# A change to a kernel

A Trainium2 kernel in raw Bass. Each change is traced through the code before it is run; then its result is given, and at the end why.

## The inputs

From the reference program:

~~~python
D_MODEL = 1024
BATCH = 1
SEQ = 256
DEPTH = 2
BRANCH_WIDTH = D_MODEL // 2
N_BRANCH = 3
POOL_WINDOWS = (2, 4, 8, 16)
POOL_GROUPS = len(POOL_WINDOWS)
POOL_WIDTH = BRANCH_WIDTH
POOL_GROUP_DIM = POOL_WIDTH // POOL_GROUPS
DA_HEAD_DIM = 64
DA_WIDTH = BRANCH_WIDTH
DA_HEADS = DA_WIDTH // (2 * DA_HEAD_DIM)
Q_BLOCK = 128
REL_BUCKETS = 32
REL_MAX_DIST = 128
RW_WIDTH = BRANCH_WIDTH
RW_HEAD_DIM = 64
RW_HEADS = RW_WIDTH // RW_HEAD_DIM
DECAY_RANK = 64
ICLR_RANK = 64
GATE_RANK = 128
RW_LOW = 2 * DECAY_RANK + 2 * ICLR_RANK + GATE_RANK
RW_SHIFT_WIDTH = 3 * RW_WIDTH + RW_LOW
RW_SPLITS = [RW_WIDTH, 2 * RW_WIDTH, 3 * RW_WIDTH,
             3 * RW_WIDTH + 2 * DECAY_RANK, 3 * RW_WIDTH + 2 * DECAY_RANK + 2 * ICLR_RANK]
GN_EPS = 64e-5
IN_SPLITS = [POOL_WIDTH, POOL_WIDTH + DA_WIDTH, POOL_WIDTH + 2 * DA_WIDTH,
             POOL_WIDTH + 3 * DA_WIDTH, POOL_WIDTH + 3 * DA_WIDTH + RW_SHIFT_WIDTH]
D_FF = 4 * D_MODEL
LN_EPS = 1e-5
GRID_W = 64
def setup_inputs(seed=0):
    out = dict(first_inputs(seed))
    for name, value in second_inputs(seed + 1).items():
        if name != "x":
            out[name + "_2"] = value
    return out
def setup_inputs(seed=0):
    import zlib
    import numpy as np
    out = dict(_drawn_inputs(seed))
    spreads = {}
    factors = {'ln0_b': 3.689,
     'pool_scale': 8.0,
     'da_lambda': 3.172,
     'da_subln_g': 8.0,
     'rw_w2': 8.0,
     'rw_a0': 8.0,
     'rw_k_k': 8.0,
     'rw_k_a': 8.0,
     'rw_r_k': 2.945,
     'rw_gn_g': 8.0,
     'rw_gn_b': 27.86,
     'b_gate': 8.0,
     'ln1_b': 3.308,
     'ln2_b': 3.36,
     'ada_b_2': 3.361,
     'norm_mix_g_2': 2.691,
     'attn_sinks_2': 64.0,
     'ssm_conv_b_2': 24.165,
     'ssm_D_2': 129.488,
     'ssm_norm_g_2': 3.747,
     'norm_ffn_g_2': 2.74}
    for name, (base, spread) in spreads.items():
        noise = np.random.default_rng([zlib.crc32(name.encode()), seed]).standard_normal(out[name].shape)
        drawn = base * np.exp(spread * noise) if base else spread * noise
        out[name] = __import__('jax').numpy.asarray(drawn.astype(out[name].dtype))
    for name, factor in factors.items():
        out[name] = (out[name] * factor).astype(out[name].dtype)
    return out
~~~

## The kernel

This version passes the check below. Parts that the changes do not touch are left out, as marked.

~~~python
from contextlib import ExitStack
import math
import numpy as np
import concourse.bass as bass
import concourse.mybir as mybir
F32 = mybir.dt.float32
ALU = mybir.AluOpType
ACT = mybir.ActivationFunctionType
AX = mybir.AxisListType
P = 128
T = 256
NT = T // P
D = 1024
KT = D // P
# ... lines 15 to 26 left out
LEVELS = 6
NSLOT = 4
SLAB = 2048
NBANK = 8
HB = 64
C_ID, C_ONE, C_BON, C_MSK, C_LVL, C_SCN, C_POOL, C_IDC, C_SEL = 0, 128, 256, 384, 896, 1664, 2176, 4224, 4288
# ... lines 33 to 40 stand in the diff
POOL_WINDOWS = (2, 4, 8, 16)
EPS2 = 1e-6
NHQ, NKV = 16, 4
QD = NHQ * 64
FF2 = 2816
# ... lines 46 to 48 left out
SH = 32
# ... lines 50 to 58 left out
def build(nc, io):
    with ExitStack() as ctx:
        MEM = ctx.enter_context(nc.sbuf_tensor("MEM", [P, 53200], F32))
        PS = ctx.enter_context(nc.psum_tensor("PS", [P, NBANK, 512], F32))
        sems = {}
        def S(name):
            if name not in sems:
                sems[name] = ctx.enter_context(nc.semaphore(name))
            return sems[name]
        cursor = [0]
        def mem(*shape, at=None):
            n = int(np.prod(shape))
            if at is None:
                at = cursor[0]
                cursor[0] += n
            assert at + n <= 53200, (at, n)
            ap = MEM[:, at:at + n]
            if len(shape) == 2:
                ap = ap.rearrange("p (a b) -> p a b", b=shape[1])
            elif len(shape) == 3:
                ap = ap.rearrange("p (a b c) -> p a b c", b=shape[1], c=shape[2])
            elif len(shape) == 4:
                ap = ap.rearrange("p (a b c d) -> p a b c d", b=shape[1], c=shape[2], d=shape[3])
            elif len(shape) == 5:
                ap = ap.rearrange("p (a b c d e) -> p a b c d e", b=shape[1], c=shape[2], d=shape[3], e=shape[4])
            return ap
        RING = mem(NSLOT, SLAB)
        CST = mem(5248)
        XTOK = mem(NT, D)
        XT = mem(KT, T)
# ... lines 89 to 94 stand in the diff
        GTE = mem(KT, T, at=cursor[0] - 2 * D)
        MRG = mem(KT, T)
        YA = mem(4, T)
        YB = mem(4, T)
        keep = cursor[0]
# ... lines 100 to 105 left out
        part = cursor[0]
# ... lines 107 to 117 left out
        ZT = mem(NZ, T + 2, at=part)
        SIG = mem(2, 4, T, at=part)
        CS = mem(2, 4, T, at=part + 2048)
        ZS = mem(NZ, T, at=part + 4096)
        KKT = mem(4, T, at=part + 7936)
# ... lines 123 to 129 stand in the diff
        UC = [mem(4, HB, at=part + GRP * i + 2560) for i in range(2)]
        UT = [mem(4, HB, at=part + GRP * i + 2816) for i in range(2)]
        UM = [mem(2, 4, HB, at=part + GRP * i + 3072) for i in range(2)]
        BKT = [mem(4, P, at=part + GRP * i + 4096) for i in range(2)]
        RH = [mem(4, 64, at=part + GRP * i + 4608) for i in range(2)]
        SA = [mem(4, 64, at=part + GRP * i + 4864) for i in range(2)]
        ST = mem(2, 4, 64, at=part + 2 * GRP)
        OH = mem(512, at=part)
        BV = mem(1024, at=part + 1024)
        FLIP = mem(P, at=part + 512)
        RB = mem(4, at=part + 700)
        BRAW = mem(NH1, NT, T, at=part + 2048)
# ... lines 142 to 156 left out
        QF = mem(8, 2 * T, at=R2B + 8192)
        KF = mem(2, 2 * T, at=R2B + 12288)
# ... lines 159 to 220 left out
        ident = CST[:, C_ID:C_ID + P]
# ... lines 222 to 252 left out
        tiles_in = {}
        n_read = {"act": 0, "dve": 0}
        eaten = {"act": 0, "dve": 0}
        def filled(eng, by, key):
            n, who, rv, bank = prods[key]
            assert who == by, key
            eaten[by] += 1
            assert eaten[by] == rv, ("consumed out of order", key, eaten[by], rv)
            eng.wait_ge(S("bank_filled"), n + 1)
            return PS[:, bank, :]
        def peek(eng, key):
            n, who, rv, bank = prods[key]
            eng.wait_ge(S("bank_filled"), n + 1)
            return PS[:, bank, :]
        def bank_of(key):
            return PS[:, prods[key][3], :]
        def emptied(eng, key):
            n, who, rv, bank = prods[key]
            eng.wait_ge(S("bank_read_by_" + who), rv)
# ... lines 272 to 280 left out
        DOWN_BANKS = ("p1", "p6", "p7", "p5", "p4", "p2", "p3")
# ... lines 282 to 293 left out
        def _(pe):
            held, spin = {}, [0, NBANK]
            def bank_for(key, b=None):
                if b is None:
                    b = spin[0] % spin[1]
                    spin[0] += 1
                if b in held:
                    emptied(pe, held[b])
                held[b] = key
                return b
            def numbered(key, by, b):
                assert key not in prods, key
                n_read[by] += 1
                prods[key] = (len(hist), by, n_read[by], b)
                hist.append(key)
# ... lines 309 to 312 left out
            def done(ins):
                ins.then_inc(S("bank_filled"), 1)
# ... lines 315 to 319 left out
            def close_slab(after=None):
                slabs[-1][3] = after or ("bank_filled", len(hist))
# ... lines 322 to 325 left out
            def channels(w, c0, cols, keys, by):
                W = a_slab(w, c0, cols)
                for c, key in enumerate(keys):
                    bank = take(key, by[c])
                    for k in range(KT):
                        ins = pe.matmul(bank[:, 0:T], W[:, k, c * P:(c + 1) * P], XT[:, k, :], start=k == 0, stop=k == KT - 1)
                    done(ins)
                close_slab()
            def tokens(w, c0, keys, by):
                W = a_slab(w, c0)
                for t, key in enumerate(keys):
                    bank = take(key, by)
                    for k in range(KT):
# ... lines 339 to 345 stand in the diff
                    for t in range(nt):
                        if half and t and turn is not None:
                            early = turn_banks(turn, 0) if turn != 3 + 2 * DEPTH else normed_banks(0)
                        banks.append(take(keyf(half, t), "dve"))
                    for s, k0 in enumerate(range(0, nk, 4)):
                        n = min(4, nk - k0)
                        if between and s < ADA_DOWN:
                            ada_slab()
                        W = b_slab(w, k0, 512 * half, n)
                        last = k0 + n == nk
                        if by_token and half and nk - 4 <= k0 + n < nk:
                            m = nk - k0 - n
# ... lines 358 to 456 left out
            for l in range(DEPTH):
                n0 = 2 * l
                W = [a_slab(w_in[l], 256 * s) for s in range(2)]
# ... lines 460 to 546 left out
                turn_o(1)
                turn_p(3)
                z_slab(5)
                attend(3)
                turn_o(2)
# ... lines 552 to 591 stand in the diff
                    yield from branch_tiles(0, YA)
                    yield from gate_tiles(1)
                    emptied(pe, ("yb", l, NH1 - 1))
                    yield from branch_tiles(1, YB)
                    yield from gate_tiles(2)
                gate_run = gate_work()
                def fill(tiles):
                    while tiles:
                        tiles -= next(gate_run)
                def slot(pair, name):
                    tiles_in[l, pair, name] = sum(next(gate_run) for _ in range(FILL_SLOT[name][pair]))
# ... lines 603 to 636 left out
                def scores(g, part):
                    d, c, wave, inst = instances(g)
                    pe.wait_ge(S("rwkv_scaled"), 2 * l + 2)
                    banks = [take((("sl", "sk")[part], l, g, half), "dve") for half in range(2)]
                    for j in range(2):
                        for half in range(2):
                            i, ct, pb, h = inst[2 * j + half]
                            rhs = KR[pb:pb + 64, d, ct, c, :, :].rearrange("p a b -> p (a b)")
                            ins = pe.matmul(banks[half][:, 256 * j:256 * j + 256], BK[pb:pb + 64, d, ct, c, part, :], rhs, start=True, stop=True)
                            if j == 1:
                                done(ins)
                def keys_turned(g):
                    d, c, wave, inst = instances(g)
                    bank = take(("bkt", l, g), "act")
                    for j in range(2):
                        for b in range(2):
                            ins = pe.transpose(bank[:, (2 * j + b) * P:(2 * j + b + 1) * P], BK[:, d, inst[2 * j][1], c, b, :], ident)
                    done(ins)
                def keys_flipped(g):
                    i2 = g % 2
                    emptied(pe, ("sl", l, g, 1))
# ... lines 658 to 664 stand in the diff
                    banks = [take(key, by) for key in keys]
                    for i in range(4):
                        for g, bank in zip(gs, banks):
                            for o in halves:
                                to = HB - o if g % 2 else o
                                ins = pe.matmul(bank[to:to + HB, i * HB:(i + 1) * HB], left(g)[o:o + HB, i, :], right(g)[o:o + HB, i, :], start=True, stop=True)
                            if i == 3:
                                done(ins)
                def level_z(gs, m):
                    for g in gs:
                        pe.wait_ge(S("level_masked"), 2 * (LEVELS - 1) * (4 * l + g // 2) + 2 * (m - 1) + g % 2 + 1)
                        if m == 1:
                            pe.wait_ge(S("inverse_begun"), 8 * l + g + 1)
                        else:
                            emptied(pe, ("dx", l, g, m - 1))
                    four_blocks(gs, [("Z", l, g, m) for g in gs], "act", lambda g: UM[g % 2][:, m % 2, :, :], lambda g: UC[g % 2])
                def level_x(gs, m):
                    for g in gs:
                        emptied(pe, ("Z", l, g, m))
                        if m > 1:
# ... lines 685 to 690 stand in the diff
                        emptied(pe, ("dxt", l, g, LEVELS - 1))
                    banks = [take(("W", l, g), "act") for g in gs]
# ... lines 693 to 699 stand in the diff
                def cross_right(gs):
                    for g in gs:
                        emptied(pe, ("W", l, g))
                    banks = [take(("XO", l, g), "act") for g in gs]
                    for i in range(4):
# ... lines 705 to 711 stand in the diff
                def right_side(g):
                    i2 = g % 2
                    d, c, wave, inst = instances(g)
                    emptied(pe, ("sk", l, g, 1))
                    if wave == 1:
                        emptied(pe, ("st", l, g - 4))
                    banks = [take(("rh", l, g, half), "act") for half in range(2)]
                    o = [banks[i % 2][:, (i // 2) * 64:(i // 2 + 1) * 64] for i in range(4)]
                    for half in range(2):
                        for i, ct, pb, h in inst[half::2]:
                            ins = pe.matmul(o[i], AK[i2][:, i, 0:P], VTK[:, c, 64 * h:64 * h + 64], start=i < 2, stop=wave == 0 and i >= 2)
                        if wave == 0:
                            done(ins)
                    if wave == 1:
                        for i, ct, pb, h in inst:
                            ins = pe.matmul(o[i], KR[pb:pb + 64, d, ct, c, 0, :], ST[pb:pb + 64, d, ct, :], start=False, stop=i >= 2)
                            if i >= 2:
                                done(ins)
                def solve(g):
                    i2 = g % 2
                    emptied(pe, ("XO", l, g))
# ... lines 733 to 739 stand in the diff
                    d, c, wave, inst = instances(g)
                    emptied(pe, ("sa", l, g))
                    if wave == 0:
                        bank = take(("st", l, g), "dve")
                        for i, ct, pb, h in inst:
                            o = bank[pb:pb + 64, (i // 2) * 64:(i // 2) * 64 + 64]
                            pe.matmul(o, BKT[i2][:, 2 * (i // 2), pb:pb + 64], SA[i2][:, i, :], start=True, stop=False)
                            ins = pe.matmul(o, BKT[i2][:, 2 * (i // 2) + 1, pb:pb + 64], VTK[:, c, 64 * h:64 * h + 64], start=False, stop=True)
                        done(ins)
# ... lines 749 to 782 stand in the diff
                    cross_right(gs)
                    slot(pair, "XO")
                    for g in gs:
                        solve(g)
                    slot(pair, "sa")
                    for g in gs:
                        outputs(g)
                fill(FILL_IN_PAIRS - sum(v for (ll, _, _), v in tiles_in.items() if ll == l))
                spin[:] = [0, NBANK]
# ... lines 792 to 807 left out
                W = []
                for s in range(2):
                    W.append(a_slab(w_up[l], 256 * s))
                banks = [take(("up", l, f), "act") for f in range(4)]
# ... lines 812 to 847 left out
            def channels2(w, c0, cols, keys, by, lo=0, hi=2 * T):
                W = a_slab(w, c0, cols)
# ... lines 850 to 856 left out
            def seven_products(w, c0, l, kind, s):
# ... lines 858 to 860 left out
                W = a_slab(w, c0)
# ... lines 862 to 876 left out
                def x_summed(step):
                    if n in firsts:
                        pe.wait_ge(S("x_summed"), 3 * firsts.index(n) + step)
# ... lines 880 to 892 left out
            def down_sevens(w):
                x, y = slice(0, T), slice(T, 2 * T)
                for half in range(2):
                    mine = [i for i in range(len(DOWN7)) if DOWN7[i][0] == half]
                    for group in [[i] for i in mine[:-2]] + [mine[-2:]]:
# ... lines 898 to 903 left out
                        if DOWN7[group[0]][1] == 0:
                            banks = {name: take((name, half), "act" if name == "p1" else "dve") for name in DOWN_BANKS}
                        pe.wait_ge(S("hid2_done"), (k0 + n) // 2)
                        for name in DOWN_BANKS:
                            if name == "p6":
                                pe.wait_ge(S("down_summed"), group[-1] + 1)
                            for t in range(NT):
                                for i in group:
                                    W = Ws[i]
# ... lines 913 to 935 left out
            def down_narrow(w):
# ... lines 937 to 939 left out
                for half in range(2):
                    mine = [i for i in range(len(NARROW)) if NARROW[i][0] == half]
                    for group in [[i] for i in mine[:-2]] + [mine[-2:]]:
# ... lines 943 to 948 left out
                        if NARROW[group[0]][1] == 0:
                            banks = [take(("n", j, half), "dve" if j else "act") for j in range(6)]
                        pe.wait_ge(S("hid2_done"), NF2 // 2 + (k0 + n) // 2)
                        for name in ("p1", "p6", "p7", "p5", "p4", "p2", "p3") if last else ("p1", "p2", "p3", "p6", "p7", "p5", "p4"):
# ... lines 953 to 955 left out
                            for i in group:
                                W = Ws[i]
# ... lines 958 to 979 left out
            def gate_by_tile(l):
                later = normed_banks(1)
                rows = [take(("gr", 3, 0, half), "act") for half in range(2)]
                W = a_slab(io["ffn_gate"][l], 0)
                banks = [take(("fg", l, c), "act") for c in range(2)]
                def part(c, t):
# ... lines 986 to 1018 left out
            W = a_slab(io["w_qkv"], QD + 256)
# ... lines 1020 to 1031 left out
            def rotated(s):
                pe.wait_ge(S("const2_loaded"), 80)
                pe.wait_ge(S("qk_joined"), (s + 1) % 5 + 1)
                for c in range(2 * s, 2 * s + 2):
                    src = KF[:, c - 8, 0:T] if c >= 8 else QF[:, c, 0:T]
# ... lines 1037 to 1085 left out
            W = a_slab(io["w_qkv"], QD + 256)
# ... lines 1087 to 1205 left out
            for g in range(NG + 1):
                if g < NG:
                    W = a_slab(w, O_XS + 256 * g)
# ... lines 1209 to 1216 left out
                if g >= 1:
                    W = a_slab(w, 256 * (g - 1))
# ... lines 1219 to 1233 left out
        def _(act):
# ... lines 1235 to 1242 left out
            def copy(key, out, view=lambda b: b, func=ACT.Copy, **kw):
                b = filled(act, "act", key)
                act.activation(out, view(b), func, **kw).then_inc(S("bank_read_by_act"), 1)
# ... lines 1246 to 1287 left out
            for l in range(DEPTH):
# ... lines 1289 to 1392 left out
                def fill(tiles):
                    for _ in range(tiles):
                        next(gate_run)
# ... lines 1396 to 1400 left out
                    act.activation(BK[:, d, :, :, 0, :], lay(CS[:, d, :, :]), ACT.Exp, scale=KAPPA).then_inc(S("decay_exp"), 1)
                    act.activation(BK[:, d, :, :, 1, :], lay(CS[:, d, :, :]), ACT.Exp, scale=KAPPA).then_inc(S("decay_exp"), 1)
                fill(FILL_LORA)
                for t in range(NT):
# ... lines 1405 to 1427 stand in the diff
                        q = HB - HB * (g % 2)
                        copy(("W", l, g), flat(ZI[g % 2][q:q + HB, :, :]), lambda b: b[q:q + HB, 0:256])
# ... lines 1430 to 1436 stand in the diff
                        copy(("sa", l, g), flat(SA[g % 2][:, :, :]), lambda b: b[:, 0:256])
                    slot("sa")
                fill(FILL_IN_PAIRS - sum(v for (ll, _, _), v in tiles_in.items() if ll == l))
                fill(FILL_MEAN)
                root(2 * l + 2)
                fill(FILL_VAR)
                for t in range(NT):
                    turned(2 * l + 1, t)
                for f in range(DFF // P):
                    copy(("up", l, f), HID[:, f, :], lambda b: b[:, 0:T], ACT.Relu)
# ... lines 1447 to 1610 left out
            def load_sums(g):
                src = bass.AP(tensor=io["cum_dram"].tensor, offset=4 * g * T, ap=[[0, P], [SH * T, 2], [1, 4 * T]])
                act.dma_start(CFR[:, g % 2, :, :].rearrange("p (d h) n -> p d (h n)", d=2), src).then_inc(S(f"group_sums{g % 2}"), 16)
            def load_exps(g):
                if g >= 2:
                    act.wait_ge(S("efr_used"), g - 1)
                for hh in range(2):
                    for d in range(2):
                        src = bass.AP(tensor=io["ecf_dram"].tensor, offset=(SH * d + 4 * g + hh) * T, ap=[[0, 64], [2 * T, 2], [1, T]])
                        act.dma_start(EFR[64 * hh:64 * hh + 64, g % 2, d, :, :], src).then_inc(S(f"group_exps{g % 2}"), 16)
# ... lines 1621 to 1683 left out
        def _(dve):
# ... lines 1685 to 1689 left out
            def read(ins):
                ins.then_inc(S("bank_read_by_dve"), 1)
# ... lines 1692 to 1702 left out
            def settle():
                dve.wait_ge(S("bank_read_by_dve"), eaten["dve"])
# ... lines 1705 to 1751 left out
            def ada_sums(n):
                dve.wait_ge(S("c_silu"), 1)
                for _ in range(n):
# ... lines 1755 to 1759 left out
                    W = RING[:, s % NSLOT, :].rearrange("p (k n) -> p k n", k=4)
# ... lines 1761 to 1825 left out
            for l in range(DEPTH):
# ... lines 1827 to 1913 left out
                def decays(d):
# ... lines 1915 to 1919 left out
                    dve.tensor_tensor(SIG[:, d, :, :], CS[:, d, :, :], SIG[:, d, :, :], ALU.subtract).then_inc(S("decay_summed"), 1)
# ... lines 1921 to 1939 left out
                def fill(tiles):
                    for _ in range(tiles):
                        next(gate_run)
# ... lines 1943 to 1980 left out
                dve.wait_ge(S("rwkv_scaled"), 2 * l + 2)
                fill(FILL_DECAY)
                eye = IDC.unsqueeze(1).to_broadcast([P, 4, HB])
                def masked(name, to, g):
# ... lines 1985 to 1994 stand in the diff
                    emptied(dve, ("ut", l, g))
                    if g % 2:
                        for o in (0, HB):
                            ins = dve.tensor_tensor(XI[1][HB - o:2 * HB - o, :, :], UT[1][o:o + HB, :, :],
                                                    LVL[o:o + HB, 1, 0, :].unsqueeze(1).to_broadcast([HB, 4, HB]), ALU.mult)
                    else:
# ... lines 2001 to 2052 stand in the diff
                        ch = d if wave == 0 else 1 - d
                        if wave == 0:
                            b = filled(dve, "dve", ("st", l, g))
                            dve.tensor_scalar(ST[:, d, 2 * hh, :], b[:, 0:64], WC[:, d, 2 * hh:2 * hh + 1], None, ALU.mult)
                            read(dve.tensor_scalar(ST[:, d, 2 * hh + 1, :], b[:, 64:128], WC[:, d, 2 * hh + 1:2 * hh + 2], None, ALU.mult))
                        b = filled(dve, "dve", ("y", l, g))
                        o = YC[:, 2 * hh:2 * hh + 2, ch * P:(ch + 1) * P]
                        bv = b[:, 0:2 * P].rearrange("p (c n) -> p c n", c=2)
                        if wave == 0:
                            read(dve.tensor_copy(o, bv))
# ... lines 2063 to 2171 left out
            def x_sums(tn):
# ... lines 2173 to 2177 left out
                dve.tensor_tensor(q(1), b22, q(0), ALU.subtract).then_inc(S("x_summed"), 1)
                dve.wait_ge(S("x_summed"), 3 * x_steps[0] - 2)
                dve.tensor_tensor(q(2), b22, b12, ALU.subtract).then_inc(S("x_summed"), 1)
                dve.tensor_tensor(q(3), b21, q(1), ALU.subtract).then_inc(S("x_summed"), 1)
            def weights(i):
                at = seven_at[i]
                dve.wait_ge(S(f"slab_loaded{at % NSLOT}"), 16 * (at // NSLOT + 1))
                W = RING[:, at % NSLOT, :].rearrange("p (k n) -> p k n", k=KT)
# ... lines 2186 to 2190 left out
                dve.tensor_tensor(q(3), a12, q(1), ALU.subtract).then_inc(S("w_summed"), 1)
# ... lines 2192 to 2214 left out
            def feed_forward_sevens(l):
# ... lines 2216 to 2225 left out
                for i in FFN7[l]:
# ... lines 2227 to 2231 left out
                    if up:
# ... lines 2233 to 2246 left out
                        dve.tensor_tensor(s4, a12, s2, ALU.subtract).then_inc(S("hid2_done"), 1)
# ... lines 2248 to 2253 left out
            def narrow_weights(i):
# ... lines 2255 to 2262 left out
                W = RING[:, at % NSLOT, 0:512 * m].rearrange("p (k n) -> p k n", k=m)
# ... lines 2264 to 2268 left out
                dve.tensor_tensor(q(3), b21, q(1), ALU.subtract).then_inc(S("narrow_summed"), 1)
# ... lines 2270 to 2320 left out
            def down_weights(i):
# ... lines 2322 to 2329 left out
                W = RING[:, at % NSLOT, 0:512 * m].rearrange("p (k n) -> p k n", k=m)
# ... lines 2331 to 2335 left out
                dve.tensor_tensor(q(3), b21, q(1), ALU.subtract).then_inc(S("down_summed"), 1)
# ... lines 2337 to 2577 left out
        def _(pool):
# ... lines 2579 to 2581 left out
            def lora(l):
                for j, src in enumerate((io["w2"][l], io["a2"][l], io["rw_g2"][l], io["pool_w"][l])):
                    pool.dma_start(LW[:, j, :], src).then_inc(S("lora_loaded"), 16)
# ... lines 2585 to 2597 left out
            for h in range(NH1):
                for q in range(NT):
                    src = bass.AP(tensor=io["bias_dram"].tensor, offset=512 * h + 128 - P * q, ap=[[1, P], [1, T]])
                    pool.dma_start(BRAW[:, h, q, :], src).then_inc(S("bias_raw"), 16)
# ... lines 2602 to 2612 left out
            for l in range(DEPTH):
                for h in range(NH1):
                    power(RMS[:, NT * h:NT * h + NT])
                for pair in range(4):
                    for m in range(1, LEVELS):
                        for g in (2 * pair, 2 * pair + 1):
                            d, i2 = g % 2, g % 2
# ... lines 2620 to 2686 left out
            for s in range(NF2 // 2):
# ... lines 2688 to 2693 left out
                pool.tensor_tensor(s2, s1, a11, ALU.subtract).then_inc(S("hid_sum_step"), 1)
                pool.wait_ge(S("hid_sum_step"), 2 * s + 2)
                pool.tensor_tensor(s4, a12, s2, ALU.subtract).then_inc(S("hid2_done"), 1)
# ... lines 2697 to 2699 left out
        def _(sp):
            for t in range(NT):
                sp.dma_start(XTOK[:, t, :], io["x"][0, t * P:(t + 1) * P, :]).then_inc(S(f"x_loaded{t}"), 16)
            for s, (src, kt, cols, last) in enumerate(slabs):
# ... lines 2704 to 2707 left out
                sp.dma_start(dst, src).then_inc(S(f"slab_loaded{s % NSLOT}"), 16)
# ... lines 2709 to 2761 left out
def kernel(**inputs):
# ... lines 2763 to 2798 left out
    io = {k: nc.dram_tensor(k, v.shape, F32, kind="ExternalInput").ap() for k, v in arrays.items()}
    io["bias_dram"] = nc.dram_tensor("bias_dram", (NH1, 512), F32, kind="Internal").ap()
    io["cum_dram"] = nc.dram_tensor("cum_dram", (64, T), F32, kind="Internal").ap()
    io["ecf_dram"] = nc.dram_tensor("ecf_dram", (64, T), F32, kind="Internal").ap()
    io["out"] = nc.dram_tensor("out", (1, T, D), F32, kind="ExternalOutput").ap()
# ... lines 2804 to 2806 left out
~~~

## The check

Each version is built for the chip and then run in the instruction-level simulator with its race detector on. The run must end, and the outputs must be finite and agree with the reference within bounds. A version can fail by a data race, a semaphore race, a deadlock, NaN or inf, wrong values, a read of memory that it has not written, or a refusal by the build. The simulator fills memory that was never written with NaN and refuses most reads of bytes that still belong to an earlier tile.

## Change 1, to the kernel above

~~~diff
--- before.py
+++ after.py
@@ -33,8 +33,10 @@
 NCST = 4352
 FILL_LORA, FILL_DECAY, FILL_MEAN, FILL_VAR = 4, 10, 1, 5
 FILL_IN_PAIRS = 40 - FILL_LORA - FILL_DECAY - FILL_MEAN - FILL_VAR
-FILL_SLOT = {"mask": (1, 1, 3, 3), "begin": (6, 6, 6, 6), ("z", 1): (3,) * 4, ("z", 2): (0,) * 4, ("z", 3): (0,) * 4, ("z", 4): (2,) * 4, ("z", 5): (2,) * 4,
-             ("x", 1): (0,) * 4, ("x", 2): (2,) * 4, ("x", 3): (2,) * 4, ("x", 4): (2,) * 4, ("x", 5): (2,) * 4, "W": (2,) * 4, "XO": (2,) * 4, "sa": (2, 2, 2, 2)}
+FILL_SLOT = {"mask": (4, 0, 0, 0), "begin": (10, 0, 0, 0),
+             ("z", 1): (2, 2, 2, 2), ("z", 2): (2, 2, 2, 2), ("z", 3): (0, 2, 2, 0), ("z", 4): (0, 2, 2, 0), ("z", 5): (2, 2, 2, 4),
+             ("x", 1): (2, 2, 2, 0), ("x", 2): (2, 2, 2, 0), ("x", 3): (0, 2, 2, 2), ("x", 4): (0, 2, 2, 2), ("x", 5): (2, 2, 2, 4),
+             "W": (4, 4, 4, 4), "XO": (2, 2, 2, 4), "sa": (2, 4, 2, 4)}
 V_MP, V_MN, V_W0, V_A0, V_KK, V_KA, V_RK, V_GG, V_GB, V_PS, V_BG, V_SG = 0, 15, 30, 38, 46, 50, 54, 58, 62, 66, 70, 94
 V_LN = 95
 NPV = 127
@@ -89,6 +91,7 @@
         SM = mem(400)
         PV2 = mem(NPV2)
         PV = mem(DEPTH, NPV)
+        LW_AT = cursor[0]
         LW = mem(4, BW)
         BIAS = mem(NH1, NT, T)
         ROWS = mem(2, D)
@@ -123,7 +126,7 @@
         IC = mem(2, 4, T, at=part + 8960)
         TMP = mem(4, T, at=part + 11008)
         GRP = 5120
-        AB = [mem(4, 256, at=part + GRP * i) for i in range(2)]
+        AB = [mem(4, 256, at=part + GRP * i) for i in range(2)] + [mem(4, 256, at=LW_AT + 1024 * i) for i in range(2)]
         AK = [mem(4, 256, at=part + GRP * i + 1024) for i in range(2)]
         XI = [mem(4, HB, at=part + GRP * i + 2048) for i in range(2)]
         ZI = [mem(4, HB, at=part + GRP * i + 2304) for i in range(2)]
@@ -339,7 +342,7 @@
                         ins = pe.matmul(bank[:, 0:256], XT[:, k, t * P:(t + 1) * P], W[:, k, :], start=k == 0, stop=k == KT - 1)
                     done(ins)
                 close_slab()
-            used = [0]
+            used, halves = [0], [0]
             def wide(w, src, nk, keyf, nt=NT, between=None, second=None, by_token=False, midway=None, turn=None):
                 for half in range(2):
                     banks = []
@@ -552,40 +555,54 @@
                 z_slab(6)
                 turn_o(3)
                 z_slab(7)
-                n_tiles = [0]
-                def open_tile(key):
-                    n_tiles[0] += 1
-                    return bank_for(key, None if spin[1] == NBANK else NBANK - 2 + n_tiles[0] % 2)
+                def pair_of_tiles(keys, by, W, c, src, nk):
+                    if spin[1] == NBANK:
+                        for j, key in enumerate(keys):
+                            b = bank_for(key)
+                            for k in range(nk):
+                                ins = pe.matmul(PS[:, b, 0:T], W[:, k, (c + j) * P:(c + j + 1) * P], src[:, k, :], start=k == 0, stop=k == nk - 1)
+                                if k < nk - 1:
+                                    yield 0
+                            numbered(key, by, b)
+                            done(ins)
+                            yield 1
+                        return
+                    banks = [bank_for(key, NBANK - 2 + j) for j, key in enumerate(keys)]
+                    for turn in range(2):
+                        if turn:
+                            pe.wait_ge(S("half_summed"), halves[0])
+                        for k in range(nk):
+                            for j, b in enumerate(banks):
+                                r = HB * (j ^ turn)
+                                for o in (0, HB):
+                                    ins = pe.matmul(PS[o:o + HB, b, 0:T], W[r:r + HB, k, (c + j) * P + o:(c + j) * P + o + HB], src[r:r + HB, k, :],
+                                                    start=turn == 0 and k == 0, stop=turn == 1 and k == nk - 1)
+                                if turn == 0 and k == nk - 1:
+                                    ins.then_inc(S("half_summed"), 1)
+                                    halves[0] += 1
+                                if turn == 1 and k == nk - 1:
+                                    numbered(keys[j], by, b)
+                                    done(ins)
+                            if turn == 0 or k < nk - 1:
+                                yield 0
+                    yield 2
                 def gate_tiles(n):
                     for s in range(4):
                         W = a_slab(w_in[l], O_G + D * n + 256 * s)
-                        for c in range(2):
-                            key = ("gl", l, n, 2 * s + c)
-                            b = open_tile(key)
-                            for k in range(KT):
-                                ins = pe.matmul(PS[:, b, 0:T], W[:, k, c * P:(c + 1) * P], XT[:, k, :], start=k == 0, stop=k == KT - 1)
-                                if k < KT - 1:
-                                    yield 0
-                            numbered(key, "act", b)
-                            done(ins)
-                            if c == 1:
-                                close_slab()
-                            yield 1
+                        work = pair_of_tiles([("gl", l, n, 2 * s + c) for c in range(2)], "act", W, 0, XT, KT)
+                        yield from shut(work, 2)
                 def branch_tiles(n, Y):
                     for s in range(2):
                         W = b_slab(w_branch[l, n], 0, 512 * s)
-                        for c in range(4):
-                            key = ("br", l, n, 4 * s + c)
-                            b = open_tile(key)
-                            for k in range(4):
-                                ins = pe.matmul(PS[:, b, 0:T], W[:, k, c * P:(c + 1) * P], Y[:, k, :], start=k == 0, stop=k == 3)
-                                if k < 3:
-                                    yield 0
-                            numbered(key, "dve", b)
-                            done(ins)
-                            if c == 3:
-                                close_slab()
-                            yield 1
+                        yield from pair_of_tiles([("br", l, n, 4 * s + c) for c in range(2)], "dve", W, 0, Y, 4)
+                        work = pair_of_tiles([("br", l, n, 4 * s + c) for c in (2, 3)], "dve", W, 2, Y, 4)
+                        yield from shut(work, 2)
+                def shut(work, tiles):
+                    for step in work:
+                        tiles -= step
+                        if tiles == 0:
+                            close_slab()
+                        yield step
                 def gate_work():
                     yield from gate_tiles(0)
                     emptied(pe, ("ya", l, 3))
@@ -658,7 +675,7 @@
                     bank = take(("ut", l, g), "act")
                     for i in range(4):
                         for o in (0, HB):
-                            ins = pe.matmul(bank[o:o + HB, i * HB:(i + 1) * HB], AB[i2][o:o + HB, i, o:o + HB], ident[o:o + HB, o:o + HB],
+                            ins = pe.matmul(bank[o:o + HB, i * HB:(i + 1) * HB], AB[g % 4][o:o + HB, i, o:o + HB], ident[o:o + HB, o:o + HB],
                                             start=True, stop=True)
                     done(ins)
                 def four_blocks(gs, keys, by, left, right, halves=(0, HB)):
@@ -685,6 +702,10 @@
                             emptied(pe, ("dxt", l, g, m - 1))
                     four_blocks(gs, [("dx", l, g, m) for g in gs], "dve", lambda g: XI[g % 2], lambda g: ZI[g % 2])
                 def level_xt(gs, m):
+                    for g in gs:
+                        emptied(pe, ("Z", l, g, m))
+                        if m > 1:
+                            emptied(pe, ("dxt", l, g, m - 1))
                     four_blocks(gs, [("dxt", l, g, m) for g in gs], "dve", lambda g: ZI[g % 2], lambda g: XI[g % 2], (0, HB) if m < LEVELS - 1 else (0,))
                 def cross_left(gs):
                     for g in gs:
@@ -693,7 +714,7 @@
                     for i in range(4):
                         for g, bank in zip(gs, banks):
                             i2, o = g % 2, HB * (g % 2)
-                            ins = pe.matmul(bank[HB - o:2 * HB - o, i * HB:(i + 1) * HB], AB[i2][o:o + HB, i, HB - o:2 * HB - o], XI[i2][o:o + HB, i, :],
+                            ins = pe.matmul(bank[HB - o:2 * HB - o, i * HB:(i + 1) * HB], AB[g % 4][o:o + HB, i, HB - o:2 * HB - o], XI[i2][o:o + HB, i, :],
                                             start=True, stop=True)
                             if i == 3:
                                 done(ins)
@@ -705,7 +726,7 @@
                         for g, bank in zip(gs, banks):
                             i2, o = g % 2, HB * (g % 2)
                             q = HB - o
-                            ins = pe.matmul(bank[o:o + HB, i * HB:(i + 1) * HB], ZI[i2][q:q + HB, i, :], AB[i2][q:q + HB, i, q:q + HB],
+                            ins = pe.matmul(bank[o:o + HB, i * HB:(i + 1) * HB], ZI[i2][q:q + HB, i, :], AB[g % 4][q:q + HB, i, q:q + HB],
                                             start=True, stop=True)
                             if i == 3:
                                 done(ins)
@@ -733,7 +754,7 @@
                     emptied(pe, ("rh", l, g, 1))
                     bank = take(("sa", l, g), "act")
                     for i in range(4):
-                        ins = pe.matmul(bank[:, i * 64:(i + 1) * 64], AB[i2][:, i, 0:P], RH[i2][:, i, :], start=True, stop=True)
+                        ins = pe.matmul(bank[:, i * 64:(i + 1) * 64], AB[g % 4][:, i, 0:P], RH[i2][:, i, :], start=True, stop=True)
                     done(ins)
                 def outputs(g):
                     i2 = g % 2
@@ -749,34 +770,43 @@
                     bank = take(("y", l, g), "dve")
                     o = [bank[64 * (i % 2):64 * (i % 2) + 64, (i // 2) * P:(i // 2 + 1) * P] for i in range(4)]
                     for i, ct, pb, h in inst:
-                        pe.matmul(o[i], SA[i2][:, i, :], AB[i2][:, i, P:2 * P], start=i < 2, stop=False)
+                        pe.matmul(o[i], SA[i2][:, i, :], AB[g % 4][:, i, P:2 * P], start=i < 2, stop=False)
                         ins = pe.matmul(o[i], VTK[:, c, 64 * h:64 * h + 64], AK[i2][:, i, P:2 * P], start=False, stop=wave == 0 and i >= 2)
                     if wave == 1:
                         for i, ct, pb, h in inst:
                             ins = pe.matmul(o[i], ST[pb:pb + 64, d, ct, :], KR[pb:pb + 64, d, ct, c, 1, :], start=False, stop=i >= 2)
                     done(ins)
                 spin[:] = [0, NBANK - 2]
+                for g in (0, 1):
+                    scores(g, 0)
+                slot(0, "mask")
+                for g in (0, 1):
+                    keys_flipped(g)
+                slot(0, "begin")
                 for pair in range(4):
                     gs = (2 * pair, 2 * pair + 1)
-                    for g in gs:
-                        scores(g, 0)
-                    if pair < 2:
-                        for g in gs:
-                            keys_turned(g)
-                    slot(pair, "mask")
-                    keys_flipped(gs[0])
-                    scores(gs[0], 1)
-                    keys_flipped(gs[1])
-                    slot(pair, "begin")
+                    follow = (2 * pair + 2, 2 * pair + 3) if pair < 3 else ()
                     for m in range(1, LEVELS):
                         level_z(gs, m)
-                        if m in (2, 3):
-                            right_side(gs[m - 2])
+                        if m == 2 and pair < 2:
+                            for g in gs:
+                                keys_turned(g)
+                        if m in (3, 4):
+                            right_side(gs[m - 3])
+                        if m == LEVELS - 1:
+                            for g in follow:
+                                keys_flipped(g)
                         slot(pair, ("z", m))
-                        level_x(gs, m)
-                        level_xt(gs, m)
-                        if m == 1:
-                            scores(gs[1], 1)
+                        if m == LEVELS - 1:
+                            level_xt(gs, m)
+                            level_x(gs, m)
+                        else:
+                            level_x(gs, m)
+                            level_xt(gs, m)
+                        if m in (1, 2):
+                            scores(gs[m - 1], 1)
+                        if m in (3, 4) and follow:
+                            scores(follow[m - 3], 0)
                         slot(pair, ("x", m))
                     cross_left(gs)
                     slot(pair, "W")
@@ -1405,23 +1435,28 @@
                     copy(("vtk", l, t), VTK[:, t, :])
                 fill(FILL_DECAY)
                 flat = lambda a: a.rearrange("p a b -> p (a b)")
+                slot = lambda name: fill(tiles_in[l, pair, name])
+                def flipped(gs):
+                    for g in gs:
+                        copy(("ut", l, g), flat(UT[g % 2][:, :, :]), lambda b: b[:, 0:256])
+                pair = 0
+                slot("mask")
+                flipped((0, 1))
+                slot("begin")
                 for pair in range(4):
                     gs = (2 * pair, 2 * pair + 1)
-                    slot = lambda name: fill(tiles_in[l, pair, name])
-                    if pair < 2:
-                        for g in gs:
-                            copy(("bkt", l, g), flat(BKT[g % 2][:, :, :]))
-                    slot("mask")
-                    for g in gs:
-                        copy(("ut", l, g), flat(UT[g % 2][:, :, :]), lambda b: b[:, 0:256])
-                    slot("begin")
                     for m in range(1, LEVELS):
                         for g in gs:
                             copy(("Z", l, g, m), flat(ZI[g % 2][:, :, :]), lambda b: b[:, 0:256])
-                        if m in (2, 3):
-                            g = gs[m - 2]
+                        if m == 2 and pair < 2:
+                            for g in gs:
+                                copy(("bkt", l, g), flat(BKT[g % 2][:, :, :]))
+                        if m in (3, 4):
+                            g = gs[m - 3]
                             for half in range(2):
                                 copy(("rh", l, g, half), RH[g % 2][:, half:4:2, :], lambda b: b[:, 0:P].rearrange("p (a b) -> p a b", a=2), scale=-1.0)
+                        if m == LEVELS - 1 and pair < 3:
+                            flipped((2 * pair + 2, 2 * pair + 3))
                         slot(("z", m))
                         slot(("x", m))
                     for g in gs:
@@ -1430,7 +1465,7 @@
                     slot("W")
                     for g in gs:
                         o = HB * (g % 2)
-                        copy(("XO", l, g), AB[g % 2][o:o + HB, :, HB - o:2 * HB - o],
+                        copy(("XO", l, g), AB[g % 4][o:o + HB, :, HB - o:2 * HB - o],
                              lambda b: b[o:o + HB, 0:256].rearrange("p (i n) -> p i n", i=4), scale=-1.0)
                     slot("XO")
                     for g in gs:
@@ -1985,10 +2020,10 @@
                     mk = MSK[:, g % 2, :].unsqueeze(1).to_broadcast([P, 2, 256])
                     for half in range(2):
                         b = filled(dve, "dve", (name, l, g, half))
-                        read(dve.tensor_tensor(to[g % 2][:, half:4:2, :], b.rearrange("p (a n) -> p a n", a=2), mk, ALU.mult))
+                        read(dve.tensor_tensor(to[g % len(to)][:, half:4:2, :], b.rearrange("p (a n) -> p a n", a=2), mk, ALU.mult))
                 def begin_left(g):
                     for o in (0, HB):
-                        ins = dve.tensor_tensor(UC[g % 2][o:o + HB, :, :], AB[g % 2][o:o + HB, :, o:o + HB],
+                        ins = dve.tensor_tensor(UC[g % 2][o:o + HB, :, :], AB[g % 4][o:o + HB, :, o:o + HB],
                                                 LVL[o:o + HB, 1 - g % 2, 0, :].unsqueeze(1).to_broadcast([HB, 4, HB]), ALU.mult)
                     return ins
                 def begin_right(g):
@@ -2001,52 +2036,67 @@
                         ins = dve.tensor_tensor(XI[0][:, :, :], UT[0][:, :, :], LVL[:, 0, 0, :].unsqueeze(1).to_broadcast([P, 4, HB]), ALU.mult)
                     link(ins)
                     dve.tensor_tensor(XI[g % 2][:, :, :], eye, XI[g % 2][:, :, :], ALU.subtract).then_inc(S("inverse_begun"), 1)
-                for pair in range(4):
-                    gs = (2 * pair, 2 * pair + 1)
-                    slot = lambda name: fill(tiles_in[l, pair, name])
+                slot = lambda name: fill(tiles_in[l, pair, name])
+                def begin_lefts(gs):
                     for g in gs:
-                        masked("sl", AB, g)
-                    settle()
-                    slot("mask")
-                    for g in gs:
+                        emptied(dve, ("sl", l, g, 1))
                         ins = begin_left(g)
                     link(ins)
                     for g in gs:
                         dve.tensor_tensor(UC[g % 2][:, :, :], eye, UC[g % 2][:, :, :], ALU.subtract)
-                    for g in gs:
-                        begin_right(g)
-                    masked("sk", AK, gs[0])
-                    slot("begin")
+                def finer(g):
+                    b = filled(dve, "dve", ("dx", l, g, m))
+                    bv = b[:, 0:256].rearrange("p (i n) -> p i n", i=4)
+                    u = UC[g % 2]
+                    if m == 1:
+                        dve.wait_ge(S("inverse_begun"), 8 * l + g + 1)
+                    if m < LEVELS - 1:
+                        read(dve.tensor_tensor(u[:, :, :], u[:, :, :], bv, ALU.subtract))
+                    else:
+                        dve.tensor_tensor(AB[g % 4][0:HB, :, 0:HB], u[0:HB, :, :], bv[0:HB, :, :], ALU.subtract)
+                        read(dve.tensor_tensor(AB[g % 4][HB:P, :, HB:P], u[HB:P, :, :], bv[HB:P, :, :], ALU.subtract))
+                def finer_turned(g):
+                    b = filled(dve, "dve", ("dxt", l, g, m))
+                    bv = b[:, 0:256].rearrange("p (i n) -> p i n", i=4)
+                    x = XI[g % 2]
+                    if m == LEVELS - 1:
+                        peek(dve, ("dx", l, g, m))
+                        o = HB * (g % 2)
+                        ins = dve.tensor_tensor(x[o:o + HB, :, :], x[0:HB, :, :], bv[o:o + HB, :, :], ALU.subtract)
+                    elif g % 2:
+                        for o in (0, HB):
+                            ins = dve.tensor_tensor(x[o:o + HB, :, :], x[o:o + HB, :, :], bv[HB - o:2 * HB - o, :, :], ALU.subtract)
+                    else:
+                        ins = dve.tensor_tensor(x[:, :, :], x[:, :, :], bv, ALU.subtract)
+                    read(ins)
+                pair = 0
+                for g in (0, 1):
+                    masked("sl", AB, g)
+                slot("mask")
+                begin_lefts((0, 1))
+                for g in (0, 1):
+                    begin_right(g)
+                slot("begin")
+                for pair in range(4):
+                    gs = (2 * pair, 2 * pair + 1)
+                    follow = (2 * pair + 2, 2 * pair + 3) if pair < 3 else ()
                     for m in range(1, LEVELS):
                         slot(("z", m))
-                        for g in gs:
-                            u = UC[g % 2]
-                            b = filled(dve, "dve", ("dx", l, g, m))
-                            bv = b[:, 0:256].rearrange("p (i n) -> p i n", i=4)
-                            if m == 1:
-                                dve.wait_ge(S("inverse_begun"), 8 * l + g + 1)
-                            if m < LEVELS - 1:
-                                read(dve.tensor_tensor(u[:, :, :], u[:, :, :], bv, ALU.subtract))
-                            else:
-                                dve.tensor_tensor(AB[g % 2][0:HB, :, 0:HB], u[0:HB, :, :], bv[0:HB, :, :], ALU.subtract)
-                                read(dve.tensor_tensor(AB[g % 2][HB:P, :, HB:P], u[HB:P, :, :], bv[HB:P, :, :], ALU.subtract))
-                        for g in gs:
-                            b = filled(dve, "dve", ("dxt", l, g, m))
-                            bv = b[:, 0:256].rearrange("p (i n) -> p i n", i=4)
-                            x = XI[g % 2]
-                            if m == LEVELS - 1:
-                                o = HB * (g % 2)
-                                ins = dve.tensor_tensor(x[o:o + HB, :, :], x[0:HB, :, :], bv[o:o + HB, :, :], ALU.subtract)
-                            elif g % 2:
-                                for o in (0, HB):
-                                    ins = dve.tensor_tensor(x[o:o + HB, :, :], x[o:o + HB, :, :], bv[HB - o:2 * HB - o, :, :], ALU.subtract)
-                            else:
-                                ins = dve.tensor_tensor(x[:, :, :], x[:, :, :], bv, ALU.subtract)
-                            read(ins)
-                        if m == 1:
-                            masked("sk", AK, gs[1])
+                        for step in (finer_turned, finer) if m == LEVELS - 1 else (finer, finer_turned):
+                            for g in gs:
+                                step(g)
+                        if m in (1, 2):
+                            masked("sk", AK, gs[m - 1])
+                        if m in (3, 4) and follow:
+                            masked("sl", AB, follow[m - 3])
                         slot(("x", m))
-                    for name in ("W", "XO", "sa"):
+                    if follow:
+                        begin_lefts(follow)
+                    slot("W")
+                    for g in follow:
+                        peek(dve, ("W", l, g - 2))
+                        begin_right(g)
+                    for name in ("XO", "sa"):
                         slot(name)
                     for g in gs:
                         d, hh, wave = g % 2, (g // 2) % 2, g // 4
~~~

### Trace

1. The hunks in order.
 - `FILL_SLOT`: new step counts per slot.
 - `LW_AT`: the start of LW.
 - `AB`: four buffers, with AB[2] and AB[3] placed over LW.
 - `halves`: a counter for the new semaphore `half_summed`.
 - `pair_of_tiles`, `shut`: fill tiles run as pairs in banks 6 and 7, with 64-row matmuls.
 - AB index `g % 2` becomes `g % 4` in keys_flipped, cross_left, cross_right, solve, outputs, the XO copy, masked, begin_left and the last-level writes of `finer`.
 - `level_xt` gains its own waits.
 - PE pair loop: the next pair's scores and flips move into m = 3, 4, 5; at m = 5 dxt precedes dx.
 - ACT: flipped, bkt and rh copies move to match.
 - DVE: `finer` and `finer_turned` are split out and swapped at m = 5; begin_lefts and begin_right for the following pair come at the pair's end; `settle()` is removed.

2. Do the slot steps end on whole pairs? A gate pair takes 2·8 = 16 steps and a branch pair 8. After 4 + 10 = 14 tiles the next pair is branch 0, c = 2, 3. FILL_IN_PAIRS is 20 tiles: 8 + 4·16 + 4·8 + 16 = 120 steps. The slots hold 34 + 30 + 28 + 28 = 120. The final `fill` therefore gets 0, and no pair is open when `spin` returns to NBANK. The single-tile branch still yields 1, so FILL_MEAN = 1 works.

3. Can two row tiles write one bank in flight together? In turn 0 bank 6 uses rows 0–63 and bank 7 rows 64–127; turn 1 swaps them. `pe.wait_ge(S("half_summed"), halves[0])` needs both increments on the last turn-0 matmuls. The Trainium skill's PSUM page says different row tiles must not access the same bank at once; this wait separates them. `start` is set only at turn 0, k = 0, on each 64-partition half, so turn 1 accumulates.

4. Numbering: `numbered` runs at the last matmul of each tile, j = 0 then 1, immediately before `done`, so `hist` follows `bank_filled` order. `shut` reaches 0 at the yield of 2 (or the second yield of 1), and the slab closes after both tiles are numbered.

5. Consumption order. PE for ACT: ut, then per level Z, bkt at m = 2, rh at 3 and 4, ut of the next pair at 5, then W, XO, sa. ACT copies in that order. PE for DVE: sl, dx, dxt, sk at 1 and 2, sl of the next pair at 3 and 4, dxt before dx at 5, then st, y. DVE matches, so the `eaten == rv` assertion holds.

6. AB over LW: 4·BW = 2048 floats if BW is 512, the size of two AB buffers of 1024. The first write is masked sl for g = 2 at pair 0, m = 3, behind PE's sl matmuls. When `lora(1)` refills LW, and whether any LW read follows the pairs, is in omitted lines; nothing rests on that here. AB[0] for g = 4 is written in pair 1, m = 3, after PE has passed outputs(0).

7. UT, UM and UC early reuse. The next pair's ut follows level_z(5) on PE, which waited `level_masked`, so masks taken from UT for the old pair are made and Z(5) has read UM and UC before ut completes. begin_lefts overwrites UC after DVE's own finer(5). begin_right overwrites XI after `peek(dve, ("W", l, g - 2))`, which means cross_left has read it.

8. XI at m = 5: finer_turned now writes x while dx, issued later, still has it as its left operand. `peek(dve, ("dx", l, g, m))` waits for dx to fill, which orders that write.

9. Who now orders the diagonal blocks of AB? At m = 5 finer writes `AB[g % 4][0:HB, :, 0:HB]` and `[HB:P, :, HB:P]`, with the read increment of dx on the second. cross_right reads `AB[g % 4][q:q + HB, i, q:q + HB]`, one of those blocks (q = 64 for g = 0, q = 0 for g = 1).
 PE's waits after dx are `emptied(pe, ("dxt", l, g, LEVELS - 1))` in cross_left and `emptied(pe, ("W", l, g))` in cross_right. Before the change DVE ran both dx reads ahead of the dxt reads, so the dxt count covered finer. Now `(finer_turned, finer)` reverses that: for pair 0, if dxt has DVE reads r and r+1, dx has r+2 and r+3. Waiting for r+1 says nothing about finer.

10. Does a bank reuse wait supply the order? `spin` cycles six banks. At m = 5 of pair 0: Z on a-4, a-3; ut on a-2, a-1; dxt on a, a+1; dx on a+2, a+3; W on a+4, a+5, which are ut's banks; XO on a, a+1, dxt's banks. XO's take repeats the wait for r+1. Only sa reaches dx's banks, and solve comes after cross_right.

11. Does a fill tile or ACT supply it? In pair 0, 14 steps precede the levels, then z1, x1, z2, x2, z5 bring 24. The second gate pair opens at step 25 in x5, and its bank_for waits for gl tiles read by ACT, finished in slot z5. Slot W runs steps 27–30, with no bank_for. The `half_summed` waits are PE's own. The W copy on ACT waits for `bank_filled` and its printed lines contain no DVE wait. So no printed path leads from finer(0) or finer(1) to the XO matmuls; DVE's four subtractions run beside PE's cross_left and ACT's two copies.

12. Could this be harmless? The engines are independent streams joined only by semaphores, as the Trainium skill's architecture overview states. Even if the subtractions usually finish first, the SBUF write and PE's read remain unordered, which a race detector reports. Off-diagonal reads in cross_left touch other bytes, and solve's full read is covered by dx's bank wait, so the hole is confined to cross_right.

13. Weighing. The pair machinery, numbering and early reuse hold on the printed lines; the LW overlap stays undecided. The reversed DVE order at m = 5 leaves cross_right's read of AB unordered on pair 0 of layer 0 already. No deadlock or build refusal was found ahead of it. The forecast is a data race on AB between DVE's finer at the last level and PE's cross_right.

Verdict before the run: it fails with a data race (chance of passing: 6 in 100).

### Result

The version failed with a data race.

~~~text
RaceCondition: Single-core race (core 0)
WRITE(MEM) without proper synchronization with prior op READ(MEM) which is DVE instruction #241, but this WRITE is only synchronized with DVE instructions through #238.
Prior Instruction I-14496 : DVE TensorTensor wait:S[bank_filled]>=167 out=[dt.float32@MEM_set+41040:[[53200, 64], [256, 4], [1, 64]]] in=[dt.float32@MEM_set+43600:[[53200, 64], [1, 256]], dt.float32@PS_set+1024:[[4096, 64], [1, 256]]] op=AluOpType.subtract 
Current Instruction I-14502 : DVE TensorTensor wait:S[bank_read_by_dve]>=66 out=[dt.float32@MEM_set+43600:[[53200, 64], [1, 256]]] in=[dt.float32@MEM_set+18512:[[53200, 64], [256, 4], [1, 64]], dt.float32@MEM_set+9472:[[53200, 64], [0, 4], [1, 64]]] op=AluOpType.mult 
~~~

## Trying a fix

The current write is `begin_left(2)` inside `begin_lefts(follow)` of pair 0: it reads AB[2] at 18512 and writes UC[0] at 43600. The prior op #241 is `finer(0)` at m = 5: it reads UC[0] rows 0–63 and writes AB[0] at 41040. The writer waits for `bank_read_by_dve` 66, the count of `("sl", l, 2, 1)`, eaten at m = 3, before the dx reads of m = 5. Step 7 took DVE's program order for enough. Moving `begin_lefts` to the pair's end without `settle()` set it off. The repair must wait for the old pair's last dx read, whose increment follows both UC reads; a wait beside the overwrite is the narrowest place. The swapped `(finer_turned, finer)` leaves the same gap in `cross_right`, as step 9 found; it gets that wait on PE.

~~~diff
--- before.py
+++ after.py
@@ -721,4 +721,5 @@
                 def cross_right(gs):
                     for g in gs:
+                        emptied(pe, ("dx", l, g, LEVELS - 1))
                         emptied(pe, ("W", l, g))
                     banks = [take(("XO", l, g), "act") for g in gs]
@@ -2041,4 +2042,6 @@
                     for g in gs:
                         emptied(dve, ("sl", l, g, 1))
+                        if g > 1:
+                            emptied(dve, ("dx", l, g - 2, LEVELS - 1))
                         ins = begin_left(g)
                     link(ins)
~~~

Each dx increment sits on the second `finer` write, after both UC reads and both diagonal AB writes, so its count orders the UC overwrite and the XO matmuls. DVE issues all these reads before `begin_lefts`, and PE fills dx before `cross_right`, so neither wait should close a cycle. No space or count changes. The main remaining risk is LW: a layer-1 reload in left-out lines could meet AB[2] and AB[3]. Left-out uses of `link` and the gate work weigh less. Chance of passing: 66 in 100.

The patched version passed the check.

The run confirms that the two waits together clear the reported race and that AB[2] and AB[3] over LW pass the check; it was not run on a chip. The `begin_lefts` wait cures that fault. The `cross_right` wait was not run alone, so its need rests on step 9's argument. The change's schedule stays; PE gives up overlap between `finer` and the XO matmuls. The LW risk was a guess at left-out lines.

## Why change 1 failed

The rule of the check, from the message, is that a DVE overwrite needs a wait, direct or through other engines, that covers an earlier DVE read of the same bytes, or an explicit drain between the two; program order does not count. In the passing kernel `settle()` stood after each pair's sl masks and waited for all of `eaten["dve"]`, the previous pair's dx reads included.

Harm on a chip is not settled: the Trainium skill's PSUM page calls the queue strict FIFO, and its VectorE page measures stale read-after-write, not a write overtaking an earlier read.

The trace in hindsight. A wrong cause carried the outcome: steps 9 to 11 blamed `cross_right` against `finer` on `AB`, while the message names DVE against DVE on `UC[0]`. The deciding error is step 7, "begin_lefts overwrites UC after DVE's own finer(5)": issue order is not a wait. Step 1 noted that "`settle()` is removed", but no step listed what it had covered. Step 13's claim that the early reuse holds on the printed lines is false for the same reason, and its forecast of a race on `AB` is not what the run reported.

The 120 steps and the bank cycle recount correctly, though the cycle rests on the left-out `take`. The AB hole of step 9 is a likely second race, not run alone; the patched version closes it with `emptied(pe, ("dx", l, g, LEVELS - 1))`. Its pass also settles step 6's LW doubt for the simulator.

To carry over. When a change removes an engine's wait on its own completions and moves work across loop trips, list every buffer that wait covered, same-engine reads before overwrites included. When two reads that share a counting semaphore swap order, recheck each wait that used the later count to cover both.
